# A change to a kernel

A Trainium2 kernel in raw Bass. Each change is traced through the code before it is run; then its result is given, and at the end why.

## The inputs

From the reference program:

~~~python
D_MODEL = 1024
BATCH = 1
SEQ = 256
DEPTH = 2
D_FF = 2816
FFN_HALF = 0.5
DN_HEAD_DIM = 128
DN_HEADS = D_MODEL // 128
DN_WIDTH = DN_HEADS * DN_HEAD_DIM
DN_CONV = 4
DN_CHUNK = 64
SB_HEAD_DIM = 128
SB_HEADS = D_MODEL // 128
SB_WIDTH = SB_HEADS * SB_HEAD_DIM
SB_BLOCK = 128
IN_SIZES = (3 * DN_WIDTH, DN_WIDTH, DN_HEADS, DN_HEADS, SB_WIDTH, SB_WIDTH, SB_WIDTH, D_MODEL, D_MODEL)
N_IN = 4 * DN_WIDTH + 2 * DN_HEADS + 3 * SB_WIDTH + 2 * D_MODEL
RMS_EPS = 1e-6
L2_EPS = 1e-6
HEAD_DIM = 64
MLA_HEADS = 6
MLA_NOPE = 64
MLA_ROPE = 32
MLA_V = 64
MLA_Q_RANK = 256
MLA_KV_RANK = 128
ROPE_THETA = 10000.0
MLA_Q_BLOCK = 128
MOBA_HEADS = 6
MOBA_BLOCK = 256
MOBA_TOPK = 3
MOBA_Q_CHUNK = 32
DIL_PATTERNS = ((128, 1), (512, 4), (2048, 16))
DIL_GROUP_HEADS = 4
DIL_HEADS = DIL_GROUP_HEADS * len(DIL_PATTERNS)
N_ALIBI = DIL_HEADS + MOBA_HEADS
N_BRANCHES = 3
NORM_EPS = 1e-6
NEG_INF = -1e30
MLA_IN = MLA_Q_RANK + MLA_KV_RANK + MLA_ROPE
MLA_OUT = MLA_HEADS * MLA_V
def setup_inputs(seed=0):
    out = dict(first_inputs(seed))
    for name, value in second_inputs(seed + 1).items():
        if name != "x":
            out[name + "_2"] = value
    return out
def setup_inputs(seed=0):
    import zlib
    import numpy as np
    out = dict(_drawn_inputs(seed))
    spreads = {}
    factors = {'ffn1_norm_2': 8.0,
     'mix_norm_2': 8.0,
     'q_norm_2': 8.0,
     'kv_norm_2': 8.0,
     'ffn2_norm_2': 8.0,
     'final_norm_2': 5.171}
    for name, (base, spread) in spreads.items():
        noise = np.random.default_rng([zlib.crc32(name.encode()), seed]).standard_normal(out[name].shape)
        drawn = base * np.exp(spread * noise) if base else spread * noise
        out[name] = jnp.asarray(drawn.astype(out[name].dtype))
    for name, factor in factors.items():
        out[name] = (out[name] * factor).astype(out[name].dtype)
    return out
~~~

## The kernel

This version passes the check below. Parts that the changes do not touch are left out, as marked.

~~~python
from contextlib import ExitStack
import numpy as np
import concourse.bass as bass
from concourse import mybir
F32 = mybir.dt.float32
F32R = mybir.dt.float32r
ACT = mybir.ActivationFunctionType
ALU = mybir.AluOpType
AX = mybir.AxisListType
ds = bass.ds
P = 128
D = 1024
KC = D // P
# ... lines 14 to 24 left out
def const_table():
# ... lines 26 to 41 left out
    ang = np.zeros((P, T), np.float32)
# ... lines 43 to 45 left out
    turn = np.zeros((P, 96))
# ... lines 47 to 93 left out
        self.base, self.loads, self.items, self.before = base, list(loads), items, before
# ... lines 95 to 127 left out
def build(nc, a, consts_dram, out_dram):
    where = const_table()[1]
    ncol = max(b for _, b in where.values())
    with ExitStack() as ctx:
# ... lines 132 to 147 left out
        zeros = put("zeros", [P], F32R)
# ... lines 149 to 167 left out
        bank = [ctx.enter_context(nc.psum_tensor(f"bank{b}", [P, 512], F32)) for b in range(8)]
# ... lines 169 to 184 left out
        s_sq = sem("squares")
        s_ss = sem("square_sums")
# ... lines 187 to 246 left out
            for kc in range(KC):
                pe.wait_ge(s_xlo, q * KC + (kc + 1))
                for c in range(2):
                    mm = product(pe, pair[first_bank_of[p.items[0][0]]][:, c, :], hi[:, kc, P * c:P * c + P], lo[:, kc, P * c:P * c + P],
                                 xn_hi[:, kc, :], xn_lo[:, kc, :], kc == 0 and c == 0, kc == KC - 1, True)
            mm.then_inc(s_used, 1)
        def features(pe, slot, out, in_hi, in_lo, k=KC, n=256, off=0, m=P):
            hi = slot_view(w_hi[slot][:, off:off + k * n], k, n)
            lo = slot_view(w_lo[slot][:, off:off + k * n], k, n)
            for c in range(n // m):
                for kc in range(k):
                    mm = product(pe, out[:, c, :], hi[:, kc, m * c:m * c + m], lo[:, kc, m * c:m * c + m],
                                 in_hi[:, kc, :], in_lo[:, kc, :], kc == 0, kc == k - 1)
            return mm
        def by_tiles(pe, p, j, out, in_hi, in_lo, ready, count):
            slot = j % RING
            pe.wait_ge(s_lo, p.base + (j + 1 + START))
            hi, lo = slot_view(w_hi[slot], KC, 256), slot_view(w_lo[slot], KC, 256)
            for kc in range(KC):
                if kc % 2 == 0:
                    pe.wait_ge(ready, count + (kc // 2 + 1))
                for c in range(2):
                    mm = product(pe, out[:, c, :], hi[:, kc, P * c:P * c + P], lo[:, kc, P * c:P * c + P],
                                 in_hi[:, kc, :], in_lo[:, kc, :], kc == 0 and c == 0, kc == KC - 1, True)
            mm.then_inc(s_used, 1)
        def tokens(pe, slot, out, in_hi, in_lo, k=KC, n=256, off=0):
            hi = slot_view(w_hi[slot][:, off:off + k * n], k, n)
            lo = slot_view(w_lo[slot][:, off:off + k * n], k, n)
            for t in range(NT):
                for kc in range(k):
                    mm = product(pe, out[:, t, 0:n], in_hi[:, kc, P * t:P * t + P], in_lo[:, kc, P * t:P * t + P],
                                 hi[:, kc, :], lo[:, kc, :], kc == 0, kc == k - 1)
            return mm
        def norm_act(act, p, q):
            split_hi(act, p, 0)
            split_hi(act, p, 1)
            for g in range(4):
                act.wait_ge(s_x, q * 4 + (g + 1))
                act.activation(work[:, 2 * g:2 * g + 2, :], x[:, 2 * g:2 * g + 2, :], ACT.Square).then_inc(s_sq, 1)
            norm_root(act, q)
            for kc in range(KC):
                act.wait_ge(s_xn, q * KC + (kc + 1))
                act.activation(xn_hi[:, kc, :], work[:, kc, :], ACT.Copy).then_inc(s_xhi, 1)
            split_hi(act, p, 2)
        def norm_root(act, q):
# ... lines 292 to 307 stand in the diff
            dve.drain()
            dve.tensor_tensor(diag[:, :, :], over(ident, NT), bc(rstd[:, :], P), ALU.mult).then_inc(s_diag, 1)
            dve.wait_ge(s_ss, q * 2 + 2)
        def norm_tile(dve, q, gain, kc):
            dve.scalar_tensor_tensor(out=work[:, kc, :], in0=x[:, kc, :], scalar=vec[:, gain + kc:gain + kc + 1],
                                     in1=bank[5][:, 0:T], op0=ALU.mult, op1=ALU.mult).then_inc(s_xn, 1)
        def norm_dve(dve, p, q, gain):
            split_lo(dve, p, 0)
            norm_scale(dve, q)
            for kc in range(KC + 1):
                if kc < KC:
                    norm_tile(dve, q, gain, kc)
                if kc:
                    dve.wait_ge(s_xhi, q * KC + kc)
                    dve.tensor_tensor(xn_lo[:, kc - 1, :], work[:, kc - 1, :], xn_hi[:, kc - 1, :].bitcast(F32),
                                      ALU.subtract).then_inc(s_xlo, 1)
            split_lo(dve, p, 1)
            split_lo(dve, p, 2)
        def ffn_sp(sp, p, gate_w, gate_at, up_w, up_at, down_w):
            def put_in(slot, src, k, n, j):
                bring(sp, slot, slot_view(raw[slot], k, n), src, p.freed(j))
            def unit(u, slots):
                j = u * 3 - 1
                put_in(slots[0], cols(gate_w, u * 256 + gate_at), KC, 256, j)
                put_in(slots[1], cols(up_w, u * 256 + up_at), KC, 256, j + 1)
                put_in(slots[2], rows(down_w)[:, ds((u - 1) * 2, 2), :], 2, D, j + 2)
            put_in(0, cols(gate_w, gate_at), KC, 256, 0)
            put_in(1, cols(up_w, up_at), KC, 256, 1)
            put_in(2, cols(gate_w, gate_at + 256), KC, 256, 2)
            put_in(0, cols(up_w, up_at + 256), KC, 256, 3)
            put_in(1, rows(down_w)[:, 0:2, :], 2, D, 4)
            with sp.Fori(2, UNITS, 1) as u:
                unit(u, (2, 0, 1))
            put_in(2, rows(down_w)[:, 2 * UNITS - 2:2 * UNITS, :], 2, D, FFN_ITEMS - 1)
        def ffn_pe(pe, p, q, f):
            pe.wait_ge(s_x, q * 4 + 4)
            pe.wait_ge(s_setup, 2)
            for b in range(4):
                pe.matmul(bank[b][:, 0:P], zeros[:, :], zeros[:, :], start=True, stop=False, skip_group_check=True)
            def project(j, slot, b):
                pe.wait_ge(s_lo, p.base + (j + 1 + START))
                features(pe, slot, pair[b], xn_hi, xn_lo).then_inc(s_used, 1)
            def down(j, slot, u, par, last=False):
                pe.wait_ge(s_hlo, f * UNITS + (u + 1))
                pe.wait_ge(s_lo, p.base + (j + 1 + START))
                hi, lo = slot_view(w_hi[slot], 2, D), slot_view(w_lo[slot], 2, D)
                def part(kk, m):
                    return product(pe, pair[m // 2][:, m % 2, :], hi[:, kk, P * m:P * m + P],
                                   lo[:, kk, P * m:P * m + P], hid_hi[par][:, kk, :], hid_lo[par][:, kk, :],
                                   False, last and kk == 1, True)
                if last:
                    for g in range(4):
                        for kk in range(2):
# ... lines 361 to 366 stand in the diff
                            mm = part(kk, m)
                    mm.then_inc(s_used, 1)
            norm_pe(pe, q)
            first_item(pe, p, q)
            project(1, 1, 5)
            with pe.Fori(1, UNITS, 2) as u:
                project(u * 3 - 1, 2, 6)
                project(u * 3, 0, 7)
                down(u * 3 + 1, 1, u - 1, 0)
                project(u * 3 + 2, 2, 4)
                project(u * 3 + 3, 0, 5)
                down(u * 3 + 4, 1, u, 1)
            down(FFN_ITEMS - 1, 2, UNITS - 1, 0, True)
        def ffn_act(act, p, q, f):
            norm_act(act, p, q)
            def turn(u, j, par, slots):
                act.wait_ge(s_used, p.base + (j + 1 + START))
                act.activation(gate_act[:, :, :], pair[4 + 2 * par], ACT.Silu).then_inc(s_gact, 1)
            def hi_hidden(u, par):
                act.wait_ge(s_hid, f * UNITS + (u + 1))
                act.activation(hid_hi[par][:, :, :], hidden[par][:, :, :], ACT.Copy).then_inc(s_hhi, 1)
            def next_hi(j, slot, n_loaded):
                act.wait_ge(loaded[slot], n_loaded)
                act.wait_ge(s_used, p.freed(j))
                act.activation(w_hi[slot][:, :], raw[slot][:, :], ACT.Copy).then_inc(s_hi, 1)
            L = p.loads
            turn(0, 0, 0, None)
            next_hi(3, 0, (L[0] + 2) * 16)
            hi_hidden(0, 0)
            next_hi(4, 1, (L[1] + 2) * 16)
            def unit(u, par, ahead=3):
                turn(u, u * 3 - 1, par, None)
                next_hi(u * 3 + 2, 2, (L[2] + (u + 1)) * 16)
                hi_hidden(u, par)
                if ahead == 3:
                    next_hi(u * 3 + 3, 0, (L[0] + (u + 2)) * 16)
                    next_hi(u * 3 + 4, 1, (L[1] + (u + 2)) * 16)
            with act.Fori(1, UNITS - 2, 2) as u:
                unit(u, 1)
                unit(u + 1, 0)
            unit(UNITS - 2, 1)
            unit(UNITS - 1, 0, 1)
        def ffn_dve(dve, p, q, f, gain):
            def lo(j, slot):
# ... lines 411 to 560 left out
        def mixer1_proj_pe(pe, pm, q, l):
            pe.wait_ge(s_rest, 16 * n_rest)
            norm_pe(pe, q)
# ... lines 564 to 975 left out
                                       skip_group_check=True)
                    mm.then_inc(s_R, 1)
                if step == "out":
                    pe.wait_ge(s_w, l * 8 + (h + 1))
                    v = sv[:, :, P * h:P * h + P]
                    pe.matmul(b[:, 0:256], v[:, 0, :], w[:, 0:256], start=True, stop=False, skip_group_check=True)
                    pe.matmul(b[:, 128:256], v[:, 1, :], w[:, 256:384], start=False, stop=True,
                              skip_group_check=True).then_inc(s_pv, 1)
        def stick_act(act, po, l, r, step):
            both = lg[:, 2 * (r % 2):2 * (r % 2) + 2, :]
            if step == "scores":
                if r == 0:
                    act.wait_ge(s_lo, po.base + (1 + START))
                for i in range(2):
                    act.wait_ge(s_z, l * 8 + (2 * r + i + 1))
                    if r >= 2:
                        act.wait_ge(s_pv, l * 8 + (2 * r + i - 3))
                    act.activation(both[:, i, :], bank[6 + i][:, 0:384], ACT.Abs)
                act.drain()
                act.activation(both, both, ACT.Exp, scale=-1.0)
                act.drain()
                act.activation(both, both, ACT.Ln, bias=eps_col[:, 2:3]).then_inc(s_ln, 1)
            for i in range(2):
                h = 2 * r + i
                if step == "sums":
                    act.wait_ge(s_R, l * 8 + (h + 1))
                    act.activation(both[:, i, :], bank[6 + i][:, 0:384], ACT.Exp).then_inc(s_w, 1)
                if step == "out":
                    act.wait_ge(s_pv, l * 8 + (h + 1))
                    act.activation(ob_hi[:, h, :], bank[6 + i][:, 0:256], ACT.Copy).then_inc(s_obhi, 1)
        def stick_dve(dve, l, r, step):
            if step == "scores":
                dve.wait_ge(s_ln, l * 4 + (r + 1))
                for i in range(2):
                    w = lg[:, 2 * (r % 2) + i, :]
                    dve.scalar_tensor_tensor(out=w, in0=bank[6 + i][:, 0:384], scalar=0.0, in1=w,
                                             op0=ALU.max, op1=ALU.add)
                dve.drain()
                for i in range(2):
                    w = lg[:, 2 * (r % 2) + i, :].rearrange("p (a n) -> p a n", a=3)[:, 0:3:2, :]
                    dve.tensor_tensor(w, w, over(C["sb_mask"][:, 0:P], 2), ALU.mult).then_inc(s_sp, 1)
            if step == "out":
                for i in range(2):
                    h = 2 * r + i
# ... lines 1020 to 1026 stand in the diff
                    mm = pe.matmul(bank[6][:, i:i + 1], osq[:, i // 2, P * (i % 2):P * (i % 2) + P], ones[:, 0:1],
                                   start=(i == 0), stop=(i % 8 == 7), skip_group_check=True)
                mm.then_inc(s_oss, 1)
            def onorm_rows(i):
                pe.wait_ge(s_odiag, l * 4 + (i + 1))
                pe.matmul(bank[4 + i][:, :], ones, odiag[i % 2][:, :, :], start=True, stop=True).then_inc(s_orow, 1)
            pe.wait_ge(s_oblo, l * 8 + 8)
            for i in range(4):
                pe.wait_ge(s_lo, po.base + (i + 1 + START))
                features(pe, i % RING, pair[i], ob_hi, ob_lo).then_inc(s_used, 1)
                if i == 0:
                    pe.wait_ge(s_oev, l * 2 + 2)
                    onorm_sums(0)
                    onorm_sums(1)
                if i == 1:
                    onorm_rows(0)
                    onorm_rows(1)
                if i > 1:
                    onorm_rows(i)
            by_tiles(pe, po, 4, pair[4], oa_hi, oa_lo, s_oalo, l * 4)
            for j in range(5, 8):
                pe.wait_ge(s_lo, po.base + (j + 1 + START))
                features(pe, j % RING, pair[j], oa_hi, oa_lo).then_inc(s_used, 1)
            by_tiles(pe, po, 8, pair[4], xn_hi, xn_lo, s_mlo, l * 4)
# ... lines 1051 to 1056 stand in the diff
                act.activation(osq[:, 4 * g:4 * g + 4, :], qT[:, 4 * g:4 * g + 4, :], ACT.Square).then_inc(s_osq, 1)
            split_hi(act, po, 3)
            act.wait_ge(s_oss, l * 2 + 2)
            act.activation(oroot[:, :], bank[6][:, 0:2 * HEADS], ACT.Sqrt, bias=eps_col[:, 0:1],
                           scale=1.0 / P).then_inc(s_oroot, 1)
            for i in range(4):
                act.wait_ge(s_oa, l * 4 + (i + 1))
                act.activation(oa_hi[:, 2 * i:2 * i + 2, :], zs[:, 2 * i:2 * i + 2, :], ACT.Copy).then_inc(s_oahi, 1)
                if i:
                    split_hi(act, po, 3 + i)
            split_hi(act, po, 7)
            for i in range(4):
                act.wait_ge(s_mg, l * 4 + (i + 1))
                act.activation(xn_hi[:, 2 * i:2 * i + 2, :], merged[:, 2 * i:2 * i + 2, :],
                               ACT.Copy).then_inc(s_mhi, 1)
                if i:
                    split_hi(act, po, 7 + i)
            split_hi(act, po, 11)
        def out1_dve(dve, po, l):
            dve.wait_ge(s_oroot, l + 1)
            dve.reciprocal(oinv[:, :], oroot[:, :])
            dve.drain()
            def diagonal(i):
                if i >= 2:
                    dve.wait_ge(s_orow, l * 4 + (i - 1))
                dve.tensor_tensor(odiag[i % 2][:, :, :], over(ident, 4), bc(oinv[:, 4 * i:4 * i + 4], P),
                                  ALU.mult).then_inc(s_odiag, 1)
            diagonal(0)
            diagonal(1)
            for i in range(4):
                s = slice(2 * i, 2 * i + 2)
                dve.wait_ge(s_orow, l * 4 + (i + 1))
                dve.tensor_tensor(qT[:, s, :], qT[:, s, :], pair[4 + i], ALU.mult)
                dve.drain()
                dve.scalar_tensor_tensor(out=zs[:, s, :], in0=qT[:, s, :], scalar=vec[:, V_DN_OUT:V_DN_OUT + 1],
                                         in1=zs[:, s, :], op0=ALU.mult, op1=ALU.mult).then_inc(s_oa, 1)
                if i < 2:
                    diagonal(i + 2)
                sb = slice(8 + 2 * i, 10 + 2 * i)
                dve.wait_ge(s_used, po.base + (i + 1 + START))
                dve.tensor_tensor(gates[:, sb, :], pair[i], gates[:, sb, :], ALU.mult)
                dve.wait_ge(s_oahi, l * 4 + (i + 1))
                dve.tensor_tensor(oa_lo[:, s, :], zs[:, s, :], oa_hi[:, s, :].bitcast(F32),
                                  ALU.subtract).then_inc(s_oalo, 1)
                if i == 2:
                    dve.wait_ge(s_lo, po.base + (5 + START))
                    split_lo(dve, po, 5)
            split_lo(dve, po, 6)
            split_lo(dve, po, 7)
            dve.drain()
            for i in range(4):
                s = slice(2 * i, 2 * i + 2)
                dve.wait_ge(s_used, po.base + (i + 5 + START))
                dve.tensor_tensor(gates[:, s, :], pair[4 + i], gates[:, s, :], ALU.mult)
                dve.drain()
                dve.tensor_tensor(merged[:, s, :], gates[:, s, :], gates[:, 8 + 2 * i:10 + 2 * i, :],
                                  ALU.add).then_inc(s_mg, 1)
                dve.wait_ge(s_mhi, l * 4 + (i + 1))
                dve.tensor_tensor(xn_lo[:, s, :], merged[:, s, :], xn_hi[:, s, :].bitcast(F32),
                                  ALU.subtract).then_inc(s_mlo, 1)
                if i:
                    split_lo(dve, po, 7 + i)
            split_lo(dve, po, 11)
            for i in range(4):
                s = slice(2 * i, 2 * i + 2)
                dve.wait_ge(s_used, po.base + (9 + i + START))
                dve.tensor_tensor(x[:, s, :], pair[4 + i], x[:, s, :], ALU.add).then_inc(s_x, 1)
        def mixer1_pe(pe, pm, po, q, l):
# ... lines 1125 to 1131 stand in the diff
                delta_act(act, po, l, G)
            out1_act(act, po, l)
        def mixer1_dve(dve, pm, po, q, l):
            mixer1_proj_dve(dve, pm, q, l)
            for G in range(2):
                delta_dve(dve, po, l, G)
            out1_dve(dve, po, l)
        def mixer1_pool(pool, po, l):
            for G in range(2):
                delta_pool(pool, l, G)
            split_lo(pool, po, 3)
            split_lo(pool, po, 4)
        mixer_sp, mixer_pe, mixer_act, mixer_dve = [mixer1_sp], [mixer1_pe], [mixer1_act], [mixer1_dve]
        slopes = [2.0 ** (-8.0 * (i + 1) / 18) for i in range(18)]
        gates2 = put("gates2", [3 * KC, T], at=shared)
        v2 = put("values2", [NT, 24 * 64], at=shared + 24576)
        mob = put("moba_qk", [6, T], at=shared + 36864)
        dil = put("dil_qk", [12, T], at=shared + 43008)
        qm = put("mla_q", [6, T], at=shared + 55296)
        km = put("mla_k", [6, T], at=shared + 61440)
        o_mob = [put(f"o_mob{i}", [3, T], F32R, at=shared + 67584 + 3072 * i) for i in range(2)]
        o_mla = [put(f"o_mla{i}", [3, T], F32R, at=shared + 73728 + 3072 * i) for i in range(2)]
        o_dil = [put(f"o_dil{i}", [2, T], F32R, at=shared + 36864 + 2048 * i) for i in range(2)]
        turned = put("turned", [2, T], at=shared + 40960)
        S = put("scores", [3, 384], at=shared + 79872)
        PT = put("probs_t", [3, 384], at=shared + 84480)
        kr = put("mla_k_rope", [T], at=shared + 89088)
        stat_at = shared + 90112
        nmax = put("neg_max", [2], at=stat_at)
        den = put("denominator", [2], at=stat_at + 64)
        rden = put("reciprocal", [2], at=stat_at + 128)
        latent = put("latent", [3, T], at=shared + 55296)
        lsq = put("latent_sq", [3, T], at=shared + 58368)
        lroot = put("latent_root", [2, T], at=shared + 61440)
        linv = put("latent_inv", [2, T], at=shared + 63488)
        c_hi = put("latent_hi", [3, T], F32R, at=shared + 73728)
        c_lo = put("latent_lo", [3, T], F32R, at=shared + 76800)
        merged2 = put("merged2", [KC, T], at=shared + 43008)
        part = [put(f"part{i}", [2, T], at=shared + 55296 + 2048 * i) for i in range(6)]
        s2_read = sem("proj2_read")
        s_lsq = sem("latent_squares")
        s_lss = sem("latent_sums")
        s_lroot = sem("latent_root")
        s_lat = sem("latent_normed")
# ... lines 1176 to 1289 left out
            cut = (lambda s: S[:, 0, s]) if k == 1 else (lambda s: S[:, 0:k, s])
            dve.tensor_reduce(nmax[:, 0:1], cut(slice(0, P)), axis, ALU.max, negate=True)
            dve.tensor_reduce(nmax[:, 1:2], cut(slice(P, 384)), axis, ALU.max, negate=True).then_inc(s_B, 1)
        def probs_dve(dve, l, n):
            k = len(units[n][1])
            dve.wait_ge(s_C, l * 16 + (n + 1))
            dve.reciprocal(rden[:, :], den[:, :])
            dve.drain()
            dve.tensor_scalar(S[:, 0:k, 0:P], S[:, 0:k, 0:P], rden[:, 0:1], None, ALU.mult)
            dve.tensor_scalar(S[:, 0:k, P:384], S[:, 0:k, P:384], rden[:, 1:2], None, ALU.mult).then_inc(s_D, 1)
        def mixer2_pe(pe, pm, po, q, l):
            norm_pe(pe, q)
            first_item(pe, pm, q)
            for j, (kind, _) in enumerate(MIX2):
                if j == 0:
                    continue
                slot = j % RING
                pe.wait_ge(s_lo, pm.base + (j + 1 + START))
                if kind == "up":
                    up_pe(pe, l)
                    continue
                if j >= RING:
                    done = sum(1 for i in range(j - 2) if i != UP)
                    pe.wait_ge(s2_read, l * (N2 - 1) + done)
                for half in range(2):
                    mm = project2(pe, kind, slot, half)
                    if half == 1:
                        mm.then_inc(s_used, 1)
                    if half == 0:
                        for n in unit_at(j - 2):
                            values_pe(pe, l, n)
                for n in unit_at(j - 1):
                    transposes_pe(pe, l, n)
                for n in unit_at(j):
                    scores_pe(pe, l, n)
                if j == 3:
                    pe.wait_ge(s_lsq, l + 1)
                    pe.matmul(bank[7][:, 0:T], ones, lsq[:, 0, :], start=True, stop=False)
                    pe.matmul(bank[7][:, 0:T], ones, lsq[:, 1, :], start=False, stop=True)
                    pe.matmul(bank[7][:, T:2 * T], ones, lsq[:, 2, :], start=True, stop=True).then_inc(s_lss, 1)
                if j == UP + 1:
                    turn = C["turn"][0:96, :]
                    pe.wait_ge(s_upr, l * 8 + 8)
                    pe.matmul(bank[3][0:96, 0:T], turn, kr[0:96, :], start=True, stop=True).then_inc(s_turn, 1)
# ... lines 1334 to 1340 stand in the diff
            out = pair[slot][:, half, 0:n] if kind in ("mv", "mv2", "dv") else pair[slot][:, half, :]
            for kc in range(KC):
                if kind in ("mv", "mv2", "dv"):
                    tk = slice(P * half, P * half + P)
                    mm = product(pe, out, xn_hi[:, kc, tk], xn_lo[:, kc, tk], hi[:, kc, :], lo[:, kc, :],
                                 kc == 0, kc == KC - 1)
                else:
                    at = 64 if kind == "ckv" and half else P * half
                    mm = product(pe, out, hi[:, kc, at:at + P], lo[:, kc, at:at + P], xn_hi[:, kc, :],
                                 xn_lo[:, kc, :], kc == 0, kc == KC - 1)
            return mm
        def up_pe(pe, l):
            slot = UP % RING
            pe.wait_ge(s_llo, l + 1)
            pe.wait_ge(s_L, l * 8 + 3)
            def window(t, at):
                return t[slot][:, at:at + P]
            for i in range(6):
                b = (3, 4, 5, 6, 7, 3)[i]
                if i == 5:
                    pe.wait_ge(s_upr, l * 8 + 1)
                for hh in range(2):
                    h = 2 * (i % 3) + hh
                    out = pair[b][:, hh, :]
                    if i < 3:
                        for kc in range(2):
                            at = 576 * kc + 96 * h
                            mm = product(pe, out, window(w_hi, at), window(w_lo, at), c_hi[:, kc, :], c_lo[:, kc, :],
                                         kc == 0, kc == 1)
                    else:
                        at = 1152 + P * h
                        mm = product(pe, out, window(w_hi, at), window(w_lo, at), c_hi[:, 2, :], c_lo[:, 2, :],
                                     True, True)
                mm.then_inc(s_up, 1)
            for t in range(NT):
                pe.wait_ge(s_upr, l * 8 + (t + 2))
                w = [x_[slot][:, 1152:1920].rearrange("p (h n) -> p h n", h=6)[:, :, 64:128] for x_ in (w_hi, w_lo)]
                tk = slice(P * t, P * t + P)
                mm = product(pe, bank[4 + t][:, 0:384].rearrange("p (h n) -> p h n", h=6), c_hi[:, 2, tk],
                             c_lo[:, 2, tk], w[0], w[1], True, True)
                mm.then_inc(s_used if t else s_up, 1)
        def mixer2_act(act, pm, po, q, l):
            norm_act(act, pm, q)
            for j, (kind, _) in enumerate(MIX2):
# ... lines 1385 to 1436 left out
                if j == 5:
                    act.wait_ge(s_lat, l + 1)
                    act.activation(c_hi[:, :, :], latent[:, :, :], ACT.Copy).then_inc(s_lhi, 1)
            out2_act(act, po, l)
        def mixer2_dve(dve, pm, po, q, l):
            norm_dve(dve, pm, q, V_MIX)
            for j, (kind, _) in enumerate(MIX2):
                if j == N2 - 1:
                    split_lo(dve, po, 0)
                for n in unit_at(j - 2):
                    if n % 2:
                        out_lo_dve(dve, l, n)
                if j == UP + 1:
                    for i in range(4):
                        if i:
                            dve.drain()
                        dve.wait_ge(s_turn, l * 4 + (i + 1))
                        m = 1 if i == 0 else 2
                        t = kr[0:96, :].unsqueeze(1) if i == 0 else qm[0:96, 2 * i - 2:2 * i, :]
                        src = pair[3 + i][0:96, 0:m, :]
                        dve.tensor_tensor(turned[0:96, 0:m, :], src, over(C["sin"], m)[0:96], ALU.mult)
                        dve.tensor_tensor(t, t, over(C["cos"], m)[0:96], ALU.mult)
                        dve.drain()
                        ins = dve.tensor_tensor(t, t, turned[0:96, 0:m, :], ALU.add)
                        if i == 0:
                            dve.drain()
                            ins = dve.tensor_copy(km[64:96, :, :], kr[64:96, :].unsqueeze(1).to_broadcast([32, 6, T]))
                        ins.then_inc(s_rope, 1)
                for n in unit_at(j):
                    max_dve(dve, l, n)
                    probs_dve(dve, l, n)
                if j + 3 < N2:
                    split_lo(dve, pm, j + 3)
                if j == 3:
                    dve.wait_ge(s_lroot, l + 1)
                    dve.reciprocal(linv[:, :, :], lroot[:, :, :])
                    dve.drain()
                    for i in range(3):
                        ins = dve.scalar_tensor_tensor(out=latent[:, i, :], in0=latent[:, i, :],
                                                       scalar=vec[:, V_QN + i:V_QN + i + 1], in1=linv[:, i // 2, :],
                                                       op0=ALU.mult, op1=ALU.mult)
                    ins.then_inc(s_lat, 1)
                if j == 5:
                    dve.wait_ge(s_lhi, l + 1)
# ... lines 1481 to 1487 stand in the diff
                pe.wait_ge(s_lo, po.base + (j + 1 + START))
                if j >= 2:
                    pe.wait_ge(s2_mg, l * 4 + (j - 1))
                for b, ((hi, lo), k0, k) in enumerate(outs):
                    if j == 0 and b == 2:
                        values_pe(pe, l, 15)
                        pe.wait_ge(s_L, l * 8 + 8)
                    mm = features(pe, j % RING, pair[3 * (j % 2) + b], hi, lo, k=k, off=256 * k0)
                mm.then_inc(s_used, 1)
            by_tiles(pe, po, 4, pair[6], xn_hi, xn_lo, s2_mlo, l * 4)
# ... lines 1498 to 1503 stand in the diff
                act.activation(gate, gate, ACT.Sigmoid).then_inc(s2_gate, 1)
            split_hi(act, po, 1)
            out_hi_act(act, l, 15)
            act.drain()
            sigmoid(0)
            split_hi(act, po, 2)
            for j in range(1, 4):
                sigmoid(j)
            for j in range(5):
                split_hi(act, po, j + 3)
                if j < 4:
                    s = slice(2 * j, 2 * j + 2)
                    act.wait_ge(s2_mg, l * 4 + (j + 1))
                    act.activation(xn_hi[:, s, :], merged2[:, s, :], ACT.Copy).then_inc(s2_mhi, 1)
        def out2_dve(dve, po, l):
            split_lo(dve, po, 1)
            out_lo_dve(dve, l, 15)
            split_lo(dve, po, 2)
            for j in range(4):
                s = slice(2 * j, 2 * j + 2)
                dve.wait_ge(s2_gate, l * 4 + (j + 1))
                dve.wait_ge(s_used, po.base + (j + 1 + START))
                p = part[3 * (j % 2):3 * (j % 2) + 3]
                for i in range(3):
                    dve.tensor_tensor(p[i][:, :, :], pair[3 * (j % 2) + i],
                                      gates2[:, KC * i + 2 * j:KC * i + 2 * j + 2, :], ALU.mult)
                dve.drain()
                dve.tensor_tensor(p[0][:, :, :], p[0][:, :, :], p[1][:, :, :], ALU.add)
                dve.drain()
                dve.tensor_tensor(merged2[:, s, :], p[0][:, :, :], p[2][:, :, :], ALU.add).then_inc(s2_mg, 1)
                dve.wait_ge(s2_mhi, l * 4 + (j + 1))
                dve.tensor_tensor(xn_lo[:, s, :], merged2[:, s, :], xn_hi[:, s, :].bitcast(F32),
                                  ALU.subtract).then_inc(s2_mlo, 1)
                if j >= 2:
                    if j == 2:
                        dve.wait_ge(s_lo, po.base + (5 + START))
                    split_lo(dve, po, j + 3)
            split_lo(dve, po, 7)
            for i in range(4):
                s = slice(2 * i, 2 * i + 2)
                dve.wait_ge(s_used, po.base + (5 + i + START))
                dve.tensor_tensor(x[:, s, :], pair[(6, 7, 0, 1)[i]], x[:, s, :], ALU.add).then_inc(s_x, 1)
        s2_gate = sem("gates2_ready")
        mixer_sp.append(mixer2_sp)
        mixer_pe.append(mixer2_pe)
        mixer_act.append(mixer2_act)
        mixer_dve.append(mixer2_dve)
        W = a
        ffn_weights = {
            (0, 0): lambda l: (W["ffn1_w_in"][l], 0, W["ffn1_w_in"][l], F, W["ffn1_w_out"][l]),
            (0, 1): lambda l: (W["ffn2_w_in"][l], 0, W["ffn2_w_in"][l], F, W["ffn2_w_out"][l]),
            (1, 0): lambda l: (W["ffn1_w_gate_2"][l], 0, W["ffn1_w_up_2"][l], 0, W["ffn1_w_down_2"][l]),
            (1, 1): lambda l: (W["ffn2_w_gate_2"][l], 0, W["ffn2_w_up_2"][l], 0, W["ffn2_w_down_2"][l]),
        }
        gain_rows = {0: [("ffn1_norm", KC), ("mix_norm", KC), ("ffn2_norm", KC), ("dn_out_norm", 1),
                         ("sb_q_norm", 1), ("sb_k_norm", 1)],
                     1: [("ffn1_norm_2", KC), ("mix_norm_2", KC), ("ffn2_norm_2", KC), ("q_norm_2", 2),
                         ("kv_norm_2", 1)]}
        block = ctx.enter_context(nc.Block())
        @block.sync
        def _(sp):
            sp.dma_start(consts[:, 0:2 * P], consts_dram[:, 0:2 * P]).then_inc(s_const, 16)
            sp.dma_start(stage[:, :, :], W["x"].rearrange("b (t p) d -> p (b t) d", p=P)).then_inc(s_const, 16)
            for b in blocks:
                with sp.Fori(0, LAYERS, 1) as l:
                    ffn_sp(sp, in_layer(plans[b], 0, l), *ffn_weights[b, 0](l))
                    if not DEV_FFN:
                        mixer_sp[b](sp, in_layer(plans[b], 1, l), in_layer(plans[b], 2, l), l)
                    ffn_sp(sp, in_layer(plans[b], LAST, l), *ffn_weights[b, 1](l))
            for t in range(NT):
                sp.wait_ge(s_y, 2 * t + 2)
                sp.dma_start(out_dram.rearrange("b (t p) d -> p (b t) d", p=P)[:, t, :],
                             stage[:, t, :]).then_inc(s_stored, 16)
            sp.wait_ge(s_stored, 16 * NT)
        @block.tensor
        def _(pe):
            pe.wait_ge(s_const, 32)
            for g in range(4):
                if g >= 2:
                    pe.wait_ge(s_x, g - 1)
                for kc in (2 * g, 2 * g + 1):
                    for t in range(NT):
                        mm = pe.transpose(pair[g % 2][:, kc % 2, P * t:P * t + P],
                                          stage[:, t, P * kc:P * kc + P], ident)
                mm.then_inc(s_xT, 1)
            pe.wait_ge(s_gains, 16 * n_gains)
            for b in range(4):
# ... lines 1591 to 1596 stand in the diff
                    if not DEV_FFN:
                        mixer_pe[b](pe, in_layer(plans[b], 1, l), in_layer(plans[b], 2, l), norm_index(b, l, 1), l)
                    ffn_pe(pe, in_layer(plans[b], LAST, l), norm_index(b, l, LAST - 1 if LAST > 1 else 1),
                           ffn_index(b, l, 1))
            q = QF
            norm_pe(pe, q)
            for g in range(4):
                t, h = g // 2, g % 2
                pe.wait_ge(s_xn, q * KC + (4 * h + 4))
                for kc in range(4):
                    mm = pe.transpose(bank[g][:, P * kc:P * kc + P], work[:, 4 * h + kc, P * t:P * t + P], ident)
                mm.then_inc(s_yT, 1)
        @block.scalar
        def _(act):
            for b in (0, 1):
                at = 0
                for name, n in gain_rows[b]:
                    act.dma_start(vrows[at:at + n, 2 * b:2 * b + 2, :],
                                  W[name].rearrange("l (k p) -> k l p", p=P)).then_inc(s_gains, 16)
                    at += n
                if b == 0:
                    act.dma_start(vrows[at:at + 96, 0:2, :],
                                  W["dn_conv_w"].rearrange("l j (k p) -> (j k) l p", p=P)).then_inc(s_gains, 16)
                else:
                    act.dma_start(vrows[at:at + KC, 3, :],
                                  W["final_norm_2"].rearrange("(k p) -> k p", p=P)).then_inc(s_gains, 16)
                    act.dma_start(vrows[at:at + KC, 2, :],
                                  W["final_norm_2"].rearrange("(k p) -> k p", p=P)).then_inc(s_gains, 16)
            for i, name in enumerate(("dn_dt_bias", "dn_a_log")):
                act.dma_start(dta[:, :, i, :], W[name].partition_broadcast(P)).then_inc(s_rest, 16)
            act.dma_start(consts[:, 2 * P:ncol], consts_dram[:, 2 * P:ncol]).then_inc(s_rest, 16)
            act.wait_ge(s_setup, 1)
            for b in blocks:
                with act.Fori(0, LAYERS, 1) as l:
                    ffn_act(act, in_layer(plans[b], 0, l), norm_index(b, l, 0), ffn_index(b, l, 0))
                    if not DEV_FFN:
                        mixer_act[b](act, in_layer(plans[b], 1, l), in_layer(plans[b], 2, l), norm_index(b, l, 1), l)
                    ffn_act(act, in_layer(plans[b], LAST, l), norm_index(b, l, LAST - 1 if LAST > 1 else 1),
                            ffn_index(b, l, 1))
            q = QF
            for g in range(4):
                act.wait_ge(s_x, 4 * q + g + 1)
                act.activation(work[:, 2 * g:2 * g + 2, :], x[:, 2 * g:2 * g + 2, :], ACT.Square).then_inc(s_sq, 1)
            norm_root(act, q)
# ... lines 1641 to 1645 left out
        def _(dve):
# ... lines 1647 to 1649 left out
            dve.memset(zeros[:, :].bitcast(F32), 0.0).then_inc(s_setup, 1)
# ... lines 1651 to 1699 left out
~~~

## The check

Each version is built for the chip and then run in the instruction-level simulator with its race detector on. The run must end, and the outputs must be finite and agree with the reference within bounds. A version can fail by a data race, a semaphore race, a deadlock, NaN or inf, wrong values, a read of memory that it has not written, or a refusal by the build. The simulator fills memory that was never written with NaN and refuses most reads of bytes that still belong to an earlier tile.

## Change 1, to the kernel above

~~~diff
--- before.py
+++ after.py
@@ -292,16 +292,23 @@
             act.wait_ge(s_ss, q * 2 + 1)
             act.activation(root[:, :], bank[4][:, 0:NT], ACT.Sqrt, bias=eps_col[:, 0:1],
                            scale=1.0 / D).then_inc(s_root, 1)
-        def norm_pe(pe, q):
-            for kc in range(KC):
-                if kc % 2 == 0:
-                    pe.wait_ge(s_sq, q * 4 + (kc // 2 + 1))
+        def keep_warm(pe, b, n):
+            for i in range(n):
+                pe.matmul(bank[b][:, 0:P], zeros[:, :], zeros[:, :], start=(i == 0), stop=(i == n - 1))
+        def square_sums(pe, q, g):
+            pe.wait_ge(s_sq, q * 4 + (g + 1))
+            for kc in (2 * g, 2 * g + 1):
                 for t in range(NT):
                     mm = pe.matmul(bank[4][:, t:t + 1], work[:, kc, P * t:P * t + P], ones[:, 0:1],
                                    start=(kc == 0 and t == 0), stop=(kc == KC - 1), skip_group_check=True)
-            mm.then_inc(s_ss, 1)
+            return mm
+        def norm_pe(pe, q):
+            square_sums(pe, q, 2)
+            square_sums(pe, q, 3).then_inc(s_ss, 1)
+            keep_warm(pe, 5, 6)
             pe.wait_ge(s_diag, q + 1)
             pe.matmul(bank[5][:, 0:T], ones, diag[:, :, :], start=True, stop=True).then_inc(s_ss, 1)
+            keep_warm(pe, 4, 8)
         def norm_scale(dve, q):
             dve.wait_ge(s_root, q + 1)
             dve.reciprocal(rstd[:, :], root[:, :])
@@ -361,6 +368,8 @@
                             for m in (2 * g, 2 * g + 1):
                                 mm = part(kk, m)
                         mm.then_inc(s_down if g < 3 else s_used, 1)
+                        if g >= 2:
+                            square_sums(pe, q + 1, g - 2)
                 else:
                     for kk in range(2):
                         for m in range(KC):
@@ -1020,7 +1029,7 @@
                     dve.wait_ge(s_obhi, l * 8 + (h + 1))
                     dve.tensor_tensor(ob_lo[:, h, :], bank[6 + i][:, 0:256], ob_hi[:, h, :].bitcast(F32),
                                       ALU.subtract).then_inc(s_oblo, 1)
-        def out1_pe(pe, po, l):
+        def out1_pe(pe, po, q, l):
             def onorm_sums(g):
                 pe.wait_ge(s_osq, l * 2 + (g + 1))
                 for i in range(8 * g, 8 * g + 8):
@@ -1051,6 +1060,8 @@
             for j in range(9, 12):
                 pe.wait_ge(s_lo, po.base + (j + 1 + START))
                 features(pe, j % RING, pair[j - 4], xn_hi, xn_lo).then_inc(s_used, 1)
+                if j >= 10:
+                    square_sums(pe, q + 1, j - 10)
         def out1_act(act, po, l):
             act.drain()
             for g in range(2):
@@ -1125,7 +1136,7 @@
             mixer1_proj_pe(pe, pm, q, l)
             for G in range(2):
                 delta_pe(pe, l, G)
-            out1_pe(pe, po, l)
+            out1_pe(pe, po, q, l)
         def mixer1_act(act, pm, po, q, l):
             mixer1_proj_act(act, pm, q, l)
             for G in range(2):
@@ -1334,7 +1345,7 @@
                     for i in range(3):
                         pe.matmul(bank[4 + i][0:96, :], turn, qm[0:96, 2 * i:2 * i + 2, :], start=True,
                                   stop=True).then_inc(s_turn, 1)
-            out2_pe(pe, po, l)
+            out2_pe(pe, po, q, l)
         def project2(pe, kind, slot, half):
             n = 128 if kind == "mv2" else 256
             hi, lo = slot_view(w_hi[slot], KC, n), slot_view(w_lo[slot], KC, n)
@@ -1481,7 +1492,7 @@
                     dve.tensor_tensor(c_lo[:, :, :], latent[:, :, :], c_hi[:, :, :].bitcast(F32),
                                       ALU.subtract).then_inc(s_llo, 1)
             out2_dve(dve, po, l)
-        def out2_pe(pe, po, l):
+        def out2_pe(pe, po, q, l):
             outs = ((o_mla, 0, 3), (o_mob, 3, 3), (o_dil, 6, 2))
             pe.wait_ge(s2_read, l * (N2 - 1) + (N2 - 1))
             for j in range(4):
@@ -1498,6 +1509,8 @@
             for j in range(5, 8):
                 pe.wait_ge(s_lo, po.base + (j + 1 + START))
                 features(pe, j % RING, pair[(6, 7, 0, 1)[j - 4]], xn_hi, xn_lo).then_inc(s_used, 1)
+            square_sums(pe, q + 1, 0)
+            square_sums(pe, q + 1, 1)
         def out2_act(act, po, l):
             def sigmoid(j):
                 gate = gates2[:, :, :].rearrange("p (i k) t -> p i (k t)", i=3)[:, :, 2 * T * j:2 * T * j + 2 * T]
@@ -1591,6 +1604,8 @@
                 n = ROWS1 if b < 2 else ROWS2
                 pe.transpose(bank[7][:, P * b:P * b + n], vrows[0:n, b, :],
                              ident[0:n, 0:n]).then_inc(s_used if b < START else s_vT, 1)
+            square_sums(pe, 0, 0)
+            square_sums(pe, 0, 1)
             for b in blocks:
                 with pe.Fori(0, LAYERS, 1) as l:
                     ffn_pe(pe, in_layer(plans[b], 0, l), norm_index(b, l, 0), ffn_index(b, l, 0))
~~~

### Trace

1. The hunks in order.
 - `norm_pe` is split. New `keep_warm(pe, b, n)` writes `bank[b][:, 0:P]` from `zeros`. New `square_sums(pe, q, g)` waits on `s_sq`, reads `work` tiles 2g and 2g+1, and writes `bank[4][:, 0:2]`. `norm_pe` now does groups 2 and 3, six warm matmuls on bank 5, the diagonal product on bank 5, and eight warm matmuls on bank 4.
 - The last `down` gets `square_sums(pe, q + 1, g - 2)` after g = 2 and g = 3.
 - `out1_pe` takes `q` and runs group 0 after item 10 and group 1 after item 11; `mixer1_pe` passes `q`.
 - `out2_pe` takes `q` and runs groups 0 and 1 at its end; `mixer2_pe` passes `q`.
 - The tensor program runs groups 0 and 1 for q = 0 after the gain transposes.

2. Are all groups summed once per q? q = 0 gets groups 0 and 1 before the loops and 2 and 3 in the first `norm_pe`. Each FFN, `out1` or `out2` then supplies 0 and 1 of q + 1. The last FFN supplies QF, and the final `norm_pe(pe, q)` adds 2 and 3. This needs q to step by one through the stages; `norm_index` is left out, but a layer's calls take indices 0, 1 and the last, and `s_x` counts of `q * 4` match four increments per stage.

3. Accumulation flags. `start=(kc == 0 and t == 0)` occurs once, at group 0. Per the Trainium skill's PSUM page it clears the bits of the whole bank on the written quadrants. Column 1 at kc = 0 then finds a clear bit and overwrites; kc = 1 to 7 add. The partial sums survive the split if no other matmul writes bank 4 between group 0 and group 3.

4. Writes to bank 4 in that gap. FFN: after g = 2 only g = 3 remains, with m = 6, 7, so `pair[3]`. Next comes `norm_pe`, or `ffn_pe`'s zero matmuls on banks 0 to 3. `out1`: after item 10 comes item 11 on `pair[7]`. `out2`: nothing follows in the stage. Start: nothing but banks 0 to 3. In `norm_pe` itself, bank 5 is warmed before the diagonal product and bank 4 only afterwards. The partial sums survive.

5. Is bank 4 free of readers when group 0 begins? In the FFN, units alternate: unit 0 uses 4 and 5, unit 1 uses 6 and 7, so unit 10 (the last, as `D_FF` / 256 = 11) uses 4 and 5. ScalarE's Silu reads bank 4, and `down` begins with `pe.wait_ge(s_hlo, f * UNITS + (u + 1))`, a count of 11 that follows the hidden product and hence that Silu. In `out1`, item 8 lands in `pair[4]`, read by the x addition with i = 0. Group 0's wait `s_sq >= 4(q+1)+1` follows ScalarE's `s_x` wait for that very addition. In `out2`, j = 3 uses banks 3 to 5; `by_tiles` for item 4 has waited for `s2_mlo` at `l * 4 + 4`, after those reads.

6. Deadlock question in the FFN. Item 32 releases its slot only after g = 3, yet group 0 is awaited before g = 3. ScalarE's next `norm_act` runs `split_hi` for items 0 and 1 before the squares. The ring places item 30 in slot 0, 31 in slot 1 and 32 in slot 2, so these splits need items 30 and 31, both counted before the last `down`. `split_hi(act, p, 2)`, which needs item 32, stands after the squares and the root. The x addition for group 0 needs `s_down`, signalled at g = 0. The body of `freed` and the tail of `ffn_dve` are left out; the printed slot order puts nothing in a cycle.

7. The same question in `out1`. Items 9, 10, 11 occupy slots 0, 1, 2. The next stage's items 0 and 1 need 9 and 10. Group 0 comes after item 10's `then_inc(s_used, 1)`, not before it, so ScalarE can reach its Square. VectorE does `split_lo(dve, po, 11)` before the additions; ScalarE's split of item 11 needs slot 2 from item 8, already used. The addition for group 0 waits for nine used items, and group 1 for ten; both are counted by then. No cycle.

8. `out2`: items 6 and 7 hold slots 0 and 1, so the next splits need all eight items. Both sums come after item 7. That placement answers the risk. At the start, group 0 needs x group 0, from transposes already issued, and splits that need `s_used` from the gain transposes, which precede it.

9. `keep_warm` on bank 5. Earlier readers: the x addition with i = 1 in `out1`, `part` products in `out2`, and the hidden product in the FFN. Group 3's wait on `s_sq` follows all four x additions on VectorE, which come after each of these reads. The next reader is `norm_tile`, which waits for `s_ss` at `q * 2 + 2`, after the diagonal product overwrote columns 0 to 255 with `start=True`.

10. `keep_warm` on bank 4. ScalarE's Sqrt reads `bank[4][:, 0:NT]`. The chain `s_root`, then VectorE's `s_diag`, then PE's `wait_ge(s_diag, q + 1)` puts the warm writes after the read. VectorE meanwhile reads bank 5, a different bank. Later products into bank 4 begin with a start flag that clears the bits, in `first_item` too through `kc == 0 and c == 0`.

11. Operands. `zeros` is a 128 by 128 float32r tile already used as both operands of the same product. First use in `norm_pe` follows `pe.wait_ge(s_setup, 2)`. The warm groups are closed with `stop` at the last trip. `ones` is needed before that wait in the new start sums; its definition is left out. `s_sq` follows ScalarE's `wait_ge(s_setup, 1)`, and PE has waited for `s_const` at 32, so either origin is likely covered.

12. `work`: could VectorE overwrite a squared tile before its sum? `norm_tile` is issued after `s_ss` reaches `q * 2 + 2`, and the PSUM page of the Trainium skill says matmuls start and complete in program order. All sums have completed by then.

13. Weighing: no fault appears in the printed lines. The riskiest new access is group 0 into bank 4 with its wait inside the last `down`; the `s_hlo` wait frees the bank, and the slot order 30, 31, 32 keeps ScalarE able to square. The forecast is a pass, with the unseen `freed` and `ffn_dve` as what remains in doubt.

Verdict before the run: it passes the check (chance of passing: 85 in 100).

### Result

The version passed the check.

## Why change 1 passed

A near version deadlocked:

~~~text
DeadlockException: Deadlock detected!
simulate(): machine quiescent with 24 timeline(s) still parked — deadlock:
  Core 0: ACT waits for PE, PE waits for ACT.
  The program has branches, so an instruction said to be still to come may never run.
  Core 0: ACT is stuck at I-11854 (Activation, kernel.py:234): item_used (Sem112) is 302 and must be >= 303. PE I-5928 (Matmult, kernel.py:243) adds 1 on each pass of its loop, and PE is stuck in that loop at I-8700; 54 more instructions would add to it.
  Core 0: PE is stuck at I-8700 (Matmult, kernel.py:302): squares (Sem115) is 32 and must be >= 33. ACT I-10937 (Activation, kernel.py:285) adds 1 on each pass of
~~~

From that version to this one:

~~~diff
--- before.py
+++ after.py
@@ -1510,6 +1510,6 @@
                 pe.wait_ge(s_lo, po.base + (j + 1 + START))
                 features(pe, j % RING, pair[(6, 7, 0, 1)[j - 4]], xn_hi, xn_lo).then_inc(s_used, 1)
-                if j >= 6:
-                    square_sums(pe, q + 1, j - 6)
+            square_sums(pe, q + 1, 0)
+            square_sums(pe, q + 1, 1)
         def out2_act(act, po, l):
             def sigmoid(j):
~~~

The easiest place to break was the end of `out2_pe`, where PE waits for squares that ScalarE computes only after preparing the next stage's weights. `norm_act` issues `split_hi(act, p, 0)` and `split_hi(act, p, 1)` before its first `ACT.Square`. With `j % RING` and three slots, output item 6 holds slot 0 and item 7 holds slot 1; the next FFN puts its items 0 and 1 there. The second split therefore likely needs item 7 counted in `s_used`.

This version calls `square_sums(pe, q + 1, 0)` after the loop, when item 7's `then_inc(s_used, 1)` is already issued.

The near version called group 0 at j = 6, before item 7. Its message shows the cycle: ACT stuck with `item_used` at 302 needing 303, PE stuck with `squares` at 32 needing 33. The target 33 is `q * 4 + (g + 1)` with index 8 and g = 0, so PE was at a group 0 wait. The one count missing is likely item 7's.

In `out1_pe`, items 9 and 10 hold slots 0 and 1, so group 0 after item 10 is safe. In the FFN, items 30 and 31 are counted before the last `down`. The rule, that an in-order queue must not wait on work needing its own later increment, follows from the code and the message.

The trace in hindsight. The forecast was right. Step 8 decided it: "the next splits need all eight items", with both sums after item 7, is what the near run bears out. Steps 6 and 7 apply the same slot check to the FFN and `out1`, and their numbers hold. Step 6 rested on the left-out `freed` and `ffn_dve`, step 2 on the left-out `norm_index`, and step 11 guessed at `ones` ("likely covered"). The pass settles these for the simulator's check: no deadlock, no unwritten read, values within bounds. Behaviour on a chip was not run.

To carry over. When a wait is moved earlier on one engine's queue across a stage boundary, list what the other engine must finish before it signals, including weight-slot splits, and check that each increment those need is issued before the moved wait.
